# A change to a kernel

A Trainium2 kernel in raw Bass. Each change is traced through the code before it is run; then its result is given, and at the end why.

## The inputs

From the reference program:

~~~python
D_MODEL = 1024
BATCH = 1
SEQ = 256
DEPTH = 2
GRID_W = 64
CTX_LEN = 256
N_MIXERS = 2
N_ATTN_LAYERS = (DEPTH + N_MIXERS - 1) // N_MIXERS
N_RET_LAYERS = DEPTH // N_MIXERS
HEAD_DIM = 64
N_HEADS = D_MODEL // HEAD_DIM
N_KV_HEADS = N_HEADS // 4
GQA_GROUP = N_HEADS // N_KV_HEADS
WINDOW = 128
ATTN_BLOCK = 128
ATTN_PROJ = (N_HEADS + 2 * N_KV_HEADS) * HEAD_DIM
RET_HEADS = D_MODEL // 256
RET_QK_DIM = D_MODEL // RET_HEADS
RET_V_DIM = 2 * D_MODEL // RET_HEADS
RET_VWIDTH = 2 * D_MODEL
RET_CHUNK = 128
RET_PROJ = 2 * D_MODEL + 2 * RET_VWIDTH
D_FF = -(-8 * D_MODEL // (3 * 256)) * 256
ROPE_BASE = 10000.0
EPS = 1e-6
NEG_INF = -1e30
CHUNK = 64
WIN_CHUNKS = WINDOW // CHUNK
BAND = (WIN_CHUNKS + 1) * CHUNK
ATTN_WIDTH = D_MODEL // 2
N_Q_HEADS = ATTN_WIDTH // HEAD_DIM
N_KV_HEADS_2 = N_Q_HEADS // 4
KV_WIDTH = N_KV_HEADS_2 * HEAD_DIM
LRU_WIDTH = D_MODEL
LRU_BLOCKS = 16
LRU_BLOCK = LRU_WIDTH // LRU_BLOCKS
CONV_WIDTH = 4
LRU_C = 8.0
N_MEM = 256
def setup_inputs(seed=0):
    out = dict(first_inputs(seed))
    for name, value in second_inputs(seed + 1).items():
        if name != "x":
            out[name + "_2"] = value
    return out
def setup_inputs(seed=0):
    import zlib
    import numpy as np
    out = dict(_drawn_inputs(seed))
    spreads = {}
    factors = {'norm1_g': 6.348,
     'norm2_g': 5.336,
     'attn_q_norm': 8.0,
     'attn_k_norm': 8.0,
     'attn_sink': 8.0,
     'ret_gn_g': 8.0,
     'gate_bias_2': 3.754,
     'attn_sinks_2': 200.0,
     'lru_ba_2': 64.0,
     'lru_bx_2': 200.0,
     'mem_norm_2': 8.0,
     'ffn1_norm_2': 8.0,
     'w_attn_out_2': 12.498,
     'conv_w_2': 7.709,
     'conv_b_2': 64.0,
     'lru_wa_2': 8.0,
     'lru_wx_2': 24.435,
     'lru_lambda_2': 8.0,
     'ffn2_norm_2': 8.0,
     'w_lru_out_2': 2.852}
    for name, (base, spread) in spreads.items():
        noise = np.random.default_rng([zlib.crc32(name.encode()), seed]).standard_normal(out[name].shape)
        drawn = base * np.exp(spread * noise) if base else spread * noise
        out[name] = jnp.asarray(drawn.astype(out[name].dtype))
    for name, factor in factors.items():
        out[name] = (out[name] * factor).astype(out[name].dtype)
    return out
~~~

## The kernel

This version passes the check below. Parts that the changes do not touch are left out, as marked.

~~~python
from contextlib import ExitStack
import numpy as np
import concourse.bass as bass
from concourse import mybir
F32 = mybir.dt.float32
F32R = mybir.dt.float32r
ALU = mybir.AluOpType
ACT = mybir.ActivationFunctionType
P = 128
D = 1024
DC = D // P
S = 256
FF = 2816
FC = FF // P
COLS = 256
KCH = 4
SLOTS = 4
# ... lines 18 to 20 left out
HEADS, HD, GROUP = 16, 64, 4
RH, RQ, RV = 4, 256, 512
WH = 8
MH = 4
# ... lines 25 to 27 left out
def shape_constants():
    tok = np.arange(S)
# ... lines 30 to 60 left out
    at, width = {}, 0
    for name, a in parts.items():
        at[name] = (width, a.shape[1])
        width += a.shape[1]
    return np.concatenate([np.asarray(a, np.float32) for a in parts.values()], axis=1), at
class Job:
    def __init__(self, unit_chunks, ends, iters, acts_from=0):
        self.unit_chunks = unit_chunks
        self.ends = ends
        self.iters = iters
        self.body = len(unit_chunks)
        self.per = len(ends)
        self.unit0 = self.block0 = self.unit_step = self.block_step = self.load0 = 0
        assert self.body % SLOTS == 0 and self.per % 2 == 0
    def unit(self, l, it, p):
        return self.unit0 + p + it * self.body + (l * self.unit_step if self.unit_step else 0)
    def split(self, l, it, p):
        return self.unit(l, it, p) - self.unit0 + self.split0
    def block(self, l, it, b):
        return self.block0 + b + it * self.per + (l * self.block_step if self.block_step else 0)
    def taken(self, l, it, b):
        return self.block(l, it, b) + 3
    def done(self, l=None):
        return self.taken(l, self.iters - 1, self.per - 1)
    def loaded(self, l, it, p):
        return 16 * (self.load0 // SLOTS + p // SLOTS + 1) + it * (16 * self.body // SLOTS) \
            + (l * (16 * self.unit_step // SLOTS) if self.unit_step else 0)
def columns(k_chunks, n):
    per_block = [KCH] * (k_chunks // KCH) + ([k_chunks % KCH] if k_chunks % KCH else [])
    blocks = 2
    while len(per_block) * blocks % SLOTS:
# ... lines 92 to 105 stand in the diff
        "attn_out": columns(4, D), "lru_out": two(D), "mem_out": columns(4, D), "w_out": two(D),
        "gub": two(2 * FF), "dnb": columns(FC, D),
    }
    u = b = 0
    for name in FIRST + SECOND:
        if name == SECOND[0]:
            u2, b2 = u, b
        jobs[name].unit0, jobs[name].block0 = u, b
        u += jobs[name].iters * jobs[name].body
        if name not in ADA:
            b += jobs[name].iters * jobs[name].per
# ... lines 117 to 128 stand in the diff
    JOBS[name].split0 = JOBS[name].unit0 - unsplit_before(name)
    JOBS[name].load0 = JOBS[name].unit0 - ringed_before(name)
def job_before(name):
    order = FIRST + SECOND
    return order[order.index(name) - 1] if name != order[0] else None
LOWS1, LOWS2 = ("rg", "gu1"), ("gua", "gub")
# ... lines 135 to 151 left out
SIDE = ("ada0b", "ada1")
def side_unit(k):
    first = JOBS[SIDE[0]]
# ... lines 155 to 170 stand in the diff
        turns[2 * t] = g
    assert max(turns) < 4 * HEADS
    return turns
SIDE_TURNS = side_turns()
ITEMS0, ITEMS_WIN, ITEMS_MEM = 4 * HEADS, 2 * WH, 2 * MH
PAIRS0, PAIRS_WIN, PAIRS_MEM = HEADS // 2, WH // 2, MH
# ... lines 177 to 191 left out
    first = [5 if n in BOTH else 4 for n in SQUARED1]
# ... lines 193 to 195 left out
def build(nc, a, out, const_at):
    J = JOBS
    st = ExitStack()
    with st:
        def sb(name, shape, dt=F32, on=st):
            return on.enter_context(nc.sbuf_tensor(name, shape, dt))
        def sem(name):
            return st.enter_context(nc.semaphore(name))
        with ExitStack() as on:
            ring = sb("ring", [P, 3 * SLOTS, KCH, COLS], F32, on)
        raw = sb("raw", [P, SLOTS, KCH, COLS])
# ... lines 207 to 214 left out
        mod = sb("mod", [P, 2, 48, 2])
# ... lines 216 to 220 left out
        sel = sb("sel", [P, 32])
        slopes = sb("slopes", [P, WH])
        c_act = sb("c_act", [P, 16])
        std = sb("std", [P, S])
# ... lines 225 to 241 left out
        gstd = sb("gstd", [P, 2])
        def arena(*parts):
            with ExitStack() as on:
# ... lines 245 to 250 stand in the diff
            ("c_pad", [P, DC, 62], F32), ("extra", [P, EXTRA, KCH, COLS], F32))
        (qk, v_tok, k_dup, _, sq_b, sd_b, rot_b, headsum, headback, partner, cos_a, sin_a) = arena(
            ("qk", [P, 10, 2 * S], F32), ("v_tok", [P, 4, 256], F32), ("k_dup", [P, 4, 2 * S], F32),
# ... lines 254 to 274 left out
        ahead, behind, since = tabs[:, 0], tabs[:, 1], tabs[:, 2]
# ... lines 276 to 285 left out
        acc = st.enter_context(nc.psum_tensor("acc", [P, 2, 2, 512], F32))
        wk = st.enter_context(nc.psum_tensor("wk", [P, 4, 512], F32))
        sc_ps = [wk[:, 0], wk[:, 1]]
        pt_ps = [wk[:, 2], acc[:, 0, 1]]
        o_ps = [wk[:, 3], acc[:, 1, 1]]
        ro_ps = [[wk[:, 2], wk[:, 3]], [acc[:, 1, 0], acc[:, 1, 1]]]
        lru_ps = [acc[:, 0], acc[:, 1], wk[:, 0:2], wk[:, 2:4]]
# ... lines 293 to 299 stand in the diff
        acc_free = sem("acc_free")
        x_done = sem("x_done")
        in_x, in_c, in_m = sem("in_x"), sem("in_c"), sem("in_m")
# ... lines 303 to 309 left out
        ada_taken, ada_sum, mod_ok, gain_ok = sem("ada_taken"), sem("ada_sum"), sem("mod_ok"), sem("gain_ok")
# ... lines 311 to 317 left out
        s_ok, m_raw, m_ok, p_ok, den_ok, rec_ok, pn_ok, t_ok, pt_ok = [sem(k) for k in (
            "s_ok", "m_raw", "m_ok", "p_ok", "den_ok", "rec_ok", "pn_ok", "t_ok", "pt_ok")]
        o_ok, o_hi_ok, o_done = sem("o_ok"), sem("o_hi_ok"), sem("o_done")
# ... lines 321 to 336 left out
        fin_t, stored = sem("fin_t"), sem("stored")
        fin_y, fin_sum, fin_std, fin_rec = sem("fin_y"), sem("fin_sum"), sem("fin_std"), sem("fin_rec")
        fin_ok = [sem("fin_ok_0"), sem("fin_ok_1")]
# ... lines 340 to 351 stand in the diff
        def chunks(w, k0, nk):
            return w[k0 * P:(k0 + nk) * P, :].rearrange("(k p) n -> p k n", p=P)
        def heads_first():
# ... lines 355 to 413 left out
        fin_ps = [[wk[:, 0], wk[:, 1]], [wk[:, 2], wk[:, 3]]]
        fin_rows = xT[:, :, S:2 * S]
        block = st.enter_context(nc.Block())
        @block.sync
        def _(sp):
            def stream(name, src, l=None):
# ... lines 420 to 426 stand in the diff
                            sp.wait_ge(units_used, job.unit(l, it, p) + 1)
                        elif held and name in ADA:
                            sp.wait_ge(lo_done, J[held].split(l, J[held].iters - 1, J[held].body - SLOTS + p) + SLOTS + 1)
                        elif held:
                            sp.wait_ge(lo_done, job.split(l, it, p) + 1)
                        s = src(l, it, p)
                        slot = raw[:, p % SLOTS]
                        dst = slot[:, 0:s.shape[1], :] if s.shape[2] == COLS else \
                            slot[:, 0:2, :].rearrange("p k n -> p (k n)").rearrange("p (c j) -> p c j", j=64)
                        sp.dma_start(dst, s).then_inc(load[p % SLOTS], 16)
                before = job_before(name)
                if job.iters == 1:
                    one(0)
                elif before is None or (before in ADA) != (name in ADA):
                    one(0, before)
                    with sp.Fori(1, job.iters) as it:
                        one(it)
                else:
                    with sp.Fori(0, job.iters) as it:
                        one(it)
            def plain(w, k_chunks, col0=0, n=None):
                per = -(-k_chunks // KCH)
                n = n or w.shape[-1]
                def src(l, it, p):
                    m = w if l is None else w[l]
                    b, u = divmod(p, per)
                    blocks = 2
                    while per * blocks % SLOTS:
                        blocks += 2
                    k0 = u * KCH
                    view = chunks(m, k0, min(KCH, k_chunks - k0))[:, :, col0:col0 + n]
                    wide = view[:, :, bass.ts(it, blocks * COLS)]
                    return wide[:, :, b * COLS:(b + 1) * COLS]
                return src
            def wide(w, col0, n):
                def src(l, it, p):
                    m = w if l is None else w[l]
                    u, b = divmod(p, 2)
                    return chunks(m, u * KCH, KCH)[:, :, col0:col0 + n][:, :, bass.ts(it, 2 * COLS)][:, :, b * COLS:(b + 1) * COLS]
# ... lines 466 to 480 stand in the diff
                    m = (gate, up)[b] if l is None else (gate, up)[b][l]
                    return chunks(m, u * KCH, KCH)[:, :, bass.ts(it, COLS)]
                return src
            sp.dma_start(ident[:, :], const("ident")).then_inc(in_prm0, 16)
            sp.dma_start(prm_rows[0:96, 0, :], a["ada_b"].rearrange("l (r f) -> (l r) f", f=P)).then_inc(in_prm0, 16)
            sp.dma_start(prm_rows[96:104, 0, :], a["c"].rearrange("l (r f) -> (l r) f", f=P)).then_inc(in_prm0, 16)
            sp.dma_start(prm_rows[104:112, 0, :], a["c_ctx"].rearrange("(r f) -> r f", f=P)).then_inc(in_prm0, 16)
            sp.dma_start(prm_rows[112:128, 0, :], a["norm1_g"].rearrange("l (r f) -> (l r) f", f=P)).then_inc(in_prm0, 16)
            first_units = plain(a["ada_w"][0], DC, 0, 2 * D)
            for k in range(4 * SLOTS):
                sp.dma_start(first_unit(k), first_units(None, k // SLOTS, k % SLOTS)).then_inc(ada_load[k], 16)
            wqkv = a["attn_w_qkv"][0]
# ... lines 493 to 503 stand in the diff
            stream("rq", plain(wr, DC, 0, D))
            stream("rk", plain(wr, DC, D, D))
            stream("rv", wide(wr, 2 * D, 2 * D))
            stream("rg", plain(wr, DC, 4 * D, 2 * D))
            stream("rwo", plain(a["ret_w_o"][0], 16))
# ... lines 509 to 535 left out
            for r in range(2):
                sp.wait_ge(fin_ok[r], 2)
                sp.dma_start(out[0, r * P:(r + 1) * P, :], rows[:, r * D:(r + 1) * D]).then_inc(stored, 16)
            sp.wait_ge(stored, 32)
        @block.gpsimd
        def _(pool):
            def tokens(dst, src, s):
                for r in range(2):
                    pool.dma_start(dst[:, r * D:(r + 1) * D], src[0, r * P:(r + 1) * P, :]).then_inc(s, 16)
# ... lines 545 to 547 left out
            pool.dma_start(sel[:, :], const("sel")).then_inc(in_ones, 16)
            for l in range(LAYERS2):
                at = 0
                for name, n in (("gate_bias_2", 24), ("conv_w_2", 32), ("ffn1_norm_2", 8), ("mix_norm_2", 8), ("conv_b_2", 8),
                                ("lru_ba_2", 8), ("lru_bx_2", 8), ("lru_lambda_2", 8), ("mem_norm_2", 8), ("ffn2_norm_2", 8)):
                    src = a[name][l].rearrange("w (r f) -> (w r) f", f=P) if name == "conv_w_2" else \
                        a[name][l].rearrange("(r f) -> r f", f=P)
                    pool.dma_start(prm_rows[at:at + n, 1 + l, :], src).then_inc(in_prm, 16)
# ... lines 556 to 588 left out
            pool.wait_ge(acc_free, J["dn0"].done())
# ... lines 590 to 605 left out
            for l in range(LAYERS2):
# ... lines 607 to 609 left out
                first, _, _ = attn_base("second", l)
                for h in range(WH):
# ... lines 612 to 616 left out
                    if h >= 4:
                        pool.wait_ge(m_raw, first + 4 * ((h - 4) // 2) + 4)
# ... lines 619 to 628 left out
        def _(pe):
            def unit_ready(job, l, it, p):
                pe.wait_ge(lo_done, job.split(l, it, p) + SLOTS + 1)
# ... lines 632 to 638 stand in the diff
                    for p in range(start, job.body):
                        b, u = divmod(p, per)
                        if u == 0 and free and isinstance(it, int) and it == 0:
                            pe.wait_ge(acc_free, free[b])
                        elif u == 0:
                            slot_free(job, l, it, b)
                        if needs:
                            pe.wait_ge(*needs(u, b))
# ... lines 647 to 660 left out
                        else:
                            t = tok if not callable(tok) else tok(b)
                            for cb in range(2):
                                o = acc[:, b % 2, cb, 0:t.stop - t.start] if merged is None else acc[:, b % 2, cb, :]
                                for k in range(nk):
# ... lines 666 to 668 left out
                                    if scaled is not None and isinstance(it, int) and cb == 0 and b == 0 and kk % 2 == 0:
                                        pe.wait_ge(y_ok_c, scaled + kk // 2 + 1)
# ... lines 671 to 681 left out
                        mm.then_inc(units_used, 1)
# ... lines 683 to 686 left out
                if isinstance(normed, tuple):
                    slot_free(job, l, 0, 0)
                    for half in range(2):
                        t = slice(half * S, half * S + S)
                        for p in range(per):
                            if not half:
                                unit_ready(job, l, 0, p)
                            for cb in range(2):
                                for k in range(KCH):
                                    if cb == 0:
                                        pe.wait_ge(h_ok, normed[half] + p * KCH + k + 1)
# ... lines 698 to 702 left out
                            if half:
                                mm.then_inc(units_used, 1)
                    one(0, per)
                    with pe.Fori(1, job.iters) as it:
                        one(it)
# ... lines 708 to 713 stand in the diff
                    with pe.Fori(1, job.iters) as it:
                        one(it)
                elif job.iters == 1:
                    one(0)
                elif free:
# ... lines 719 to 724 left out
            def wide_product(name, l, it, tiles, banks, free):
                job = J[name]
                for u in range(2):
                    unit_ready(job, l, it, 2 * u + 1)
                    for n, r in enumerate(tiles):
                        if u == 0 and free[n]:
                            pe.wait_ge(acc_free, free[n])
# ... lines 732 to 736 left out
                    mm.then_inc(units_used, 2)
            def rv_product():
                job = J["rv"]
                for it in range(job.iters):
                    if it == 0:
                        free = [job.block(None, 0, 0) + 1, None, job.block(None, 0, 1) + 1, None]
                    elif it == 1:
                        free = [None] * 4
                    else:
                        free = [job.taken(None, it - 2, 0), None, job.taken(None, it - 2, 1), None]
                    wide_product("rv", None, it, range(4), rv_ps[it % 2], free)
            def modulation(landed, u, row, bank, first):
# ... lines 749 to 751 left out
                mm.then_inc(units_used, 1)
            def first_modulation(n):
                pe.wait_ge(ada_load[n], 16)
                modulation(first_unit(n), n % 2, n // 2 * 2, side_bank(1), n == 0)
            def side_modulation(k):
                g = group_of(k)
# ... lines 758 to 766 stand in the diff
                for h in range(2):
                    mm = pe.matmul(o[:, h], ada_s[:, at, h * P:(h + 1) * P], sel[:, 0:2 * n].rearrange("p (i w) -> p i w", w=2),
                                   start=True, stop=True)
                return mm
            def both_sums(name):
                pe.wait_ge(both_ok, pooled_both(name, 2))
                for half in range(2):
                    t = slice(half * S, half * S + S)
                    pe.wait_ge(sqb_ok, squared_before(name, None) + 4 + half)
                    for n, src in enumerate((sq_total[:, t], act_buf[:, 0, t], act_buf[:, 1, t])):
# ... lines 777 to 784 left out
            def norm(n, half, l=None):
                pe.wait_ge(sq_ok, n + 1 if l is None else 3 + l)
                src, dst = normed_in(n, half), norm_sums(n, half)
# ... lines 788 to 790 left out
            def turn_in(src, s, banks):
                pe.wait_ge(s, 32)
                for g in range(4):
# ... lines 794 to 797 left out
                    dst = banks[g].rearrange("p (c t) -> p c t", c=2)
# ... lines 799 to 803 left out
            def attention(which, blocks, l=None, beside=None, turns={}):
                first, pair0, _ = attn_base(which, l)
                again = which != "first"
                steps = 2 * len(blocks)
                for s in attn_steps(blocks):
                    if s < steps:
                        gs, _ = blocks[s // 2]
                        if s or again:
                            pe.wait_ge(m_raw, first + 2 * s)
# ... lines 813 to 818 left out
                    if 0 <= t < steps:
                        gs, _ = blocks[t // 2]
                        for n, G in enumerate(gs):
# ... lines 822 to 825 left out
                            for c in range(G["nk"] // P):
                                mm = pe.transpose(pt_ps[n][:, c * P:(c + 1) * P], G["probs"][:, j % PROBS, c * P:(c + 1) * P], ident[:, :])
                            if j in turns:
                                g = turns[j]
                                blocks_g = (SIDE_GROUPS[g][1] - SIDE_GROUPS[g][0]) // 2
                                pe.wait_ge(ada_taken, g + 2)
                                mm = turn_modulations(1 + g, blocks_g, pt_ps[n][:, S:S + 4 * blocks_g])
                            mm.then_inc(t_ok, 1)
                    q = block_at(s, O_LAG, blocks)
                    if q is not None:
                        gs, _ = blocks[q]
                        pe.wait_ge(pt_ok, first + 4 * q + 4)
                        for G in gs:
                            if G["pair"] >= 2 or again:
                                pe.wait_ge(o_done, pair0 + G["pair"] - 1)
                        tiles = gs[0]["nk"] // P
                        for c in range(tiles):
                            for n, G in enumerate(gs):
# ... lines 844 to 851 stand in the diff
            def turn_parameters(dst, tiles):
                for t in tiles:
                    n = (P, CUR, CUR, PRM3)[t]
                    mm = pe.transpose(dst[:, t * P:t * P + n], prm_rows[0:n, t, :], ident[0:n, 0:n])
# ... lines 856 to 868 left out
            norm(0, 0)
            modulation_units(2)
            pe.wait_ge(x_done, X_START)
            norm(1, 1)
            modulation_units(3)
            pe.wait_ge(ada_taken, 1)
            turn_modulations(0, 8, wk[:, 0, 0:32]).then_inc(ada_sum, 1)
            both = slice(0, 2 * S)
            product("q0", tok=both, normed=(0, 8))
            pe.wait_ge(in_prm, 16 * PRM_DMAS)
            pe.wait_ge(mod_ok, 1)
            turn_parameters(wk[:, 0], range(1, 4))
            pe.wait_ge(prm_ok, 3)
            def head_sums(cs):
                pe.wait_ge(in_attn, 96)
                for c in cs:
                    pe.wait_ge(hsq, c + 1)
                    pe.matmul(wk[0:20, 0, :], headsum[:, c, :], sq_b[:, c % 2, :], start=(c == 0), stop=(c == 9)).then_inc(hss, 1)
# ... lines 887 to 890 left out
            for c in range(11):
                if c < 10:
                    if c >= 2:
                        pe.wait_ge(hn, c - 1)
                    pe.matmul(wk[:, 1 + c % 2, :], headback[:, HEAD_ORDER[c], :], sd_b[:, 0, :], start=True, stop=True).then_inc(hback, 1)
# ... lines 896 to 900 left out
                    pe.matmul(part_ps[b % 2][:, 0:S], partner[:, :], qk[:, HEAD_ORDER[b], 0:S], start=True, stop=True).then_inc(hperm, 1)
                beside_first(c - 11)
            pe.wait_ge(hqk, 10)
# ... lines 904 to 911 stand in the diff
            rv_product()
            product("rg", merged=h_all, free=[J["rv"].taken(None, 2, 0), J["rv"].taken(None, 2, 1)])
            def scores(h):
                pe.wait_ge(rope_ok, 8)
                pe.wait_ge(acc_free, J["rv"].done())
# ... lines 917 to 924 left out
            def values(h):
                pe.wait_ge(acc_free, J["rv"].done())
                pe.wait_ge(rp_ok, 2 * h + 2)
                if h == 1:
                    pe.wait_ge(acc_free, J["rg"].done())
# ... lines 930 to 936 left out
            def turn_y(h):
                if h:
                    pe.wait_ge(z_ok, h)
                else:
                    pe.wait_ge(acc_free, J["rg"].done())
# ... lines 942 to 959 left out
            for l in range(LAYERS2):
# ... lines 961 to 1003 left out
                def recurrence_out(i):
# ... lines 1005 to 1019 left out
                    if quarter == 3:
                        mm.then_inc(units_used, 1)
                recurrence_out(-1)
                attention("second", heads_second(), l, recurrence_out)
                _, pair0, _ = attn_base("second", l)
# ... lines 1025 to 1048 left out
            token_sums([sq_of[:, 1, 0, :], sq_of[:, 1, 1, :]], False, True).then_inc(fin_sum, 1)
            turn_rows(range(6, 8))
        @block.scalar
        def _(act):
# ... lines 1053 to 1059 stand in the diff
                act.wait_ge(zero_ok, 1 + l)
                src = raw[:, p, 0:2, :].rearrange("p k n -> p (k n)").rearrange("p (c j) -> p c j", j=64)
                dst = w_diag[:, p - 2, 0].rearrange("p (c j) -> p c j", j=P)
                act.copy(dst[0:64, :, 0:64], src[0:64])
                act.copy(dst[64:128, :, 64:128], src[64:128]).then_inc(hi_done, 1)
            def block_done(job, l, it, b):
                act.wait_ge(units_used, job.unit(l, it, job.ends[b]) + SLOTS + 1)
# ... lines 1067 to 1088 left out
            def rest(name, evac, l=None, table=None, between=(), first=LAG):
                job, late = J[name], evac[1] if isinstance(evac, tuple) else None
# ... lines 1091 to 1130 left out
            def deviations(n, half, shift=None, split_out=True, layer=0, between=None, then=None):
                t = slice(half * S, half * S + S)
                src = normed_in(n, half)
# ... lines 1134 to 1160 left out
            def pair_high(n, shift, layer=0, between=None, beside=None):
                for half in range(2):
                    if half and between:
                        between()
                    for c in range(DC):
                        act.wait_ge(nf_ok, (n + half) * 8 + c + 1)
                        act.activation(h_hi[:, c, half * S:half * S + S], normed_in(n + half, half)[:, c, :], ACT.Identity,
                                       bias=mod[:, layer, shift * 8 + c, half:half + 1]).then_inc(nh_ok, 1)
# ... lines 1169 to 1187 left out
            def attention(which, blocks, l=None, beside=None, turns={}):
# ... lines 1189 to 1191 left out
                for s in attn_steps(blocks):
# ... lines 1193 to 1195 left out
                    if s < steps:
                        gs, _ = blocks[s // 2]
# ... lines 1198 to 1208 left out
                    if 0 <= t < steps:
                        gs, _ = blocks[t // 2]
                        q, r = divmod(t, 2)
                        for n, G in enumerate(gs):
                            j = 2 * t + n
                            tiles = G["nk"] // P
                            act.wait_ge(t_ok, first + j + 1)
                            if q >= 2 or again:
# ... lines 1217 to 1223 stand in the diff
                    q = block_at(s, H_LAG, blocks)
                    if q is not None:
                        for _, o, hi, _ in blocks[q][1]:
# ... lines 1227 to 1233 stand in the diff
            def scaled_high(name, n, gain_col):
                def evac(l, it, b):
                    k = it * J[name].per + b
                    act.wait_ge(acc_free, J[name].taken(l, it, b))
                    if gain_col is not None:
# ... lines 1239 to 1246 left out
            def q0(l, it, b):
                act.copy(qk[:, bass.ts(it, 4), :][:, 2 * b:2 * b + 2, :], acc[:, b % 2]).then_inc(acc_free, 1)
            def kv0(l, it, b):
                if b == 0:
                    act.copy(qk[:, 8:10, :], acc[:, 0]).then_inc(acc_free, 1)
# ... lines 1252 to 1254 left out
            def gate_up(name, T, n0):
                def evac(l, it, b):
# ... lines 1257 to 1261 left out
                    else:
                        act.wait_ge(acc_free, J[name].taken(l, it, 1))
                        act.copy(hid_hi[:, bass.ts(it, 2), :], act_buf[:]).then_inc(hid_hi_ok, 1)
                return evac
            def gate_up_merged(name, n0, scaled):
                buf, up = act_buf[:, :, 0:S], act_buf[:, :, S:2 * S]
                def evac(l, it, b):
                    n = n0 + it + (l * 22 if l is not None else 0)
                    if b == 0:
                        act.wait_ge(hid_ok, n)
                        act.copy(buf, acc[:, 0, :, S:2 * S]).then_inc(low_ok, 1)
                    else:
                        act.copy(up, acc[:, 1, :, S:2 * S]).then_inc(low_ok, 1)
# ... lines 1275 to 1279 left out
                def late(l, it):
                    n = n0 + it + (l * 22 if l is not None else 0)
                    act.wait_ge(gm_ok, n - 10)
                    act.copy(hid_hi[:, bass.ts(it, 2), 0:S], buf).then_inc(hid_hi_ok, 1)
# ... lines 1284 to 1295 left out
            def rv(l, it, b):
                act.wait_ge(rope_ok, 8)
                src = (acc[:, 0], acc[:, 1], wk[:, 0:2], wk[:, 2:4])[2 * (it % 2) + b]
                act.copy(r_v[:, 2 * b:2 * b + 2, it * 2 * COLS:(it + 1) * 2 * COLS], src).then_inc(acc_free, 1)
            def rg(l, it, b):
                dst = lambda: r_g[:, bass.ts(it, 4), :][:, 2 * b:2 * b + 2, :]
                act.copy(dst(), acc[:, b % 2, :, S:2 * S]).then_inc(low_ok, 1)
                act.wait_ge(acc_free, J["rg"].taken(l, it, b))
                dst = dst()
# ... lines 1305 to 1319 left out
            def kvlru(l, it, b):
                if b == 0:
                    act.copy(v_T[:], acc[:, 0, 0, 0:S]).then_inc(acc_free, 1)
# ... lines 1323 to 1327 left out
                else:
                    dst, bias = (R, BA) if b < 4 else (GI, BX)
# ... lines 1330 to 1334 left out
            def q_e(l, it, b):
                act.copy(q_2[:, 2 * b:2 * b + 2, :], acc[:, b, :, 0:S]).then_inc(acc_free, 1)
            def cq_e(l, it, b):
                act.copy(cq_2[:, 2 * b:2 * b + 2, :], acc[:, b, :, 0:S]).then_inc(acc_free, 1)
            def mem_out(l, it, b):
                act.wait_ge(mg_ok, 1 + b + l * 4)
                act.copy(h_hi[:, 2 * b:2 * b + 2, S:2 * S], gates[:, 2 * b:2 * b + 2, :]).then_inc(mgh_ok, 1)
# ... lines 1342 to 1345 left out
            act.copy(c_pad[:, :, 30:32], c_act[:].rearrange("p (w k) -> p k w", w=2)).then_inc(c_wide_ok, 1)
# ... lines 1347 to 1355 left out
            for c in range(10):
                if c == 8:
                    tail("kv0", kv0)
                act.wait_ge(acc_free, J["kv0"].taken(None, 0, 0) if c >= 8 else J["q0"].done())
# ... lines 1360 to 1364 left out
            act.activation(sd_b[0:20, 0, :], wk[0:20, 0, :], ACT.Sqrt, bias=eps[0:20, 0:1], scale=1.0 / HD).then_inc(hstd, 1)
            act.preload_act_table(ACT.Exp)
            for i in range(-SIDE_START - 1, 0):
                beside_first(i)
                c = {-7: 0, -5: 1}.get(i)
                if c is not None:
                    act.wait_ge(hqk, c + 1)
                    for g in range(2):
                        for half in range(2):
                            act.copy(k_dup[64 * half:64 * half + 64, 2 * c + g, :], qk[64 * g:64 * g + 64, 8 + c, :]).then_inc(kd_ok, 1)
# ... lines 1375 to 1388 stand in the diff
            pair_deviations(4, 0, 1, lambda: step("rq", None, None, 0, 3))
            rest("rq", rope(0, False), first=4)
            head("rk", None, "rq", rope(0, False))
            rest("rk", rope(4, True))
            head("rv", None, "rk", rope(4, True))
# ... lines 1394 to 1405 left out
            def z_high(h):
                act.wait_ge(z_ok, h + 1)
                act.copy(z_hi[:, 4 * h:4 * h + 4, :], act_buf[:].rearrange("p a (b t) -> p (a b) t", b=2)).then_inc(zh_ok, 1)
# ... lines 1409 to 1515 left out
        def _(dve):
            def split(job, l, it, p):
                s, nk = p % SLOTS, job.unit_chunks[p]
                dve.wait_ge(hi_done, job.split(l, it, p) + 1)
                dve.tensor_tensor(w_lo[:, s, 0:nk, :], raw[:, s, 0:nk, :], w_hi[:, s, 0:nk, :], ALU.subtract).then_inc(lo_done, 1)
            def split_diag(job, l, p):
                src = raw[:, p, 0:2, :].rearrange("p k n -> p (k n)").rearrange("p (c j) -> p c j", j=64)
# ... lines 1523 to 1550 left out
            def rest(name, evac, l=None, between=(), first=LAG):
                job, late = J[name], evac[1] if isinstance(evac, tuple) else None
# ... lines 1553 to 1617 left out
            def attention(which, blocks, l=None, beside=None):
                first, pair0, _ = attn_base(which, l)
                again = which != "first"
                steps = 2 * len(blocks)
                for s in attn_steps(blocks):
                    if s < steps:
                        gs, _ = blocks[s // 2]
# ... lines 1625 to 1645 left out
                    if 0 <= t < steps:
                        gs, _ = blocks[t // 2]
# ... lines 1648 to 1725 left out
            def residual2_last(name, factor, bpi):
                plain = residual2_merged(name, factor, bpi, None, None)
# ... lines 1728 to 1735 left out
            def gate_up_merged(name, n0, scaled):
# ... lines 1737 to 1751 left out
                def late(l, it):
# ... lines 1753 to 1798 left out
            def modulations(n, layer, src, c0, c1):
                dve.tensor_tensor(mod[:, layer, c0:c1, :], src, prm[:, 0, 48 * layer + c0:48 * layer + c1].unsqueeze(2)
                                  .broadcast_to((P, c1 - c0, 2)), ALU.add).then_inc(mod_ok, 1)
                dve.wait_ge(mod_ok, n)
                for k, norm_g in ((0, prm[:, 0, NORM1 + 8 * layer:NORM1 + 8 * layer + 8]), (1, prm[:, 3, NORM2 + 8 * layer:NORM2 + 8 * layer + 8])):
                    if c0 <= 8 + 24 * k < c1:
                        dve.scalar_tensor_tensor(gain[:, layer, k], mod[:, layer, 8 + 24 * k:16 + 24 * k, :], 1.0,
                                                 norm_g.unsqueeze(2).broadcast_to((P, DC, 2)), ALU.add, ALU.mult).then_inc(gain_ok, 1)
                dve.wait_ge(gain_ok, (1, 2, 4)[n - 1])
# ... lines 1808 to 1835 left out
            dve.tensor_copy(prm[:, 3, 0:PRM3], wk[:, 0, 3 * P:3 * P + PRM3]).then_inc(prm_ok, 1)
# ... lines 1837 to 1885 left out
            lam = soft[:, 8:24].rearrange("p (l n) -> p l n", l=2)
            dve.tensor_scalar(lam_s[:, :, 0, :], lam, -8.0, None, ALU.mult)
            chained(dve.tensor_scalar(lam_s[:, :, 1, :], lam, -16.0, None, ALU.mult))
# ... lines 1889 to 1900 stand in the diff
            dve.wait_ge(in_rope, 32)
            rest("rq", rope(0, r_q), first=4)
            head("rk", None, "rq", rope(0, r_q))
            rest("rk", rope(4, r_k))
            head("rv", None, "rk", rope(4, r_k))
# ... lines 1906 to 1925 left out
            rg = add_high("rg", four(r_g))
# ... lines 1927 to 1982 left out
            for l in range(LAYERS2):
# ... lines 1984 to 2008 left out
                def conv(g, w):
                    if w == 0:
                        dve.wait_ge(acc_free, J["xr"].taken(l, g, 1))
                    for i in range(4):
                        c, before = 4 * g + i, 16 * g + 4 * (w - 1) + i + 1 + l * 32
                        src, tap = XR[:, c, 1 + w:1 + w + S], cur[:, CONV_W + 8 * w + c:CONV_W + 8 * w + c + 1]
# ... lines 2015 to 2119 left out
        data = table if name == "shape_constants" else np.ascontiguousarray(inputs[name])
# ... lines 2121 to 2126 left out
~~~

## The check

Each version is built for the chip and then run in the instruction-level simulator with its race detector on. The run must end, and the outputs must be finite and agree with the reference within bounds. A version can fail by a data race, a semaphore race, a deadlock, NaN or inf, wrong values, a read of memory that it has not written, or a refusal by the build. The simulator fills memory that was never written with NaN and refuses most reads of bytes that still belong to an earlier tile.

## Change 1, to the kernel above

~~~diff
--- before.py
+++ after.py
@@ -92,14 +92,14 @@
         blocks += 2
     units = per_block * blocks
     return Job(units, [len(per_block) * (b + 1) - 1 for b in range(blocks)], n // COLS // blocks)
-FIRST = ["ada0a", "q0", "kv0", "ada0b", "ada1", "wo0", "gu0", "dn0", "rq", "rk", "rv", "rg", "rwo", "gu1", "dn1"]
+FIRST = ["ada0a", "q0", "kv0", "ada0b", "ada1", "wo0", "ada1b", "gu0", "dn0", "rq", "rk", "rv", "rg", "rwo", "gu1", "dn1"]
 SECOND = ["gua", "dna", "memk", "memv", "xr", "yr", "q", "kvlru", "gates", "cq", "lru_out", "attn_out",
           "mem_out", "w_out", "gub", "dnb"]
 def plan():
     two = lambda n: columns(DC, n)
     jobs = {
         "ada0a": two(2 * D), "ada0b": two(4 * D), "q0": two(D), "kv0": two(512), "wo0": two(D), "gu0": two(2 * FF), "dn0": columns(FC, D),
-        "ada1": two(6 * D), "rq": two(D), "rk": two(D), "rv": Job([KCH] * 4, [3, 3], 4), "rg": two(2 * D), "rwo": columns(16, D),
+        "ada1": two(4 * D), "ada1b": two(2 * D), "rq": two(D), "rk": two(D), "rv": Job([KCH] * 4, [3, 3], 4), "rg": two(2 * D), "rwo": columns(16, D),
         "gu1": two(2 * FF), "dn1": columns(FC, D),
         "gua": two(2 * FF), "dna": columns(FC, D), "memk": two(512), "memv": Job([KCH] * 4, [3, 3], 1), "xr": two(D), "yr": two(D),
         "gates": two(3 * D), "kvlru": Job([4, 4, 2, 2], [1, 1, 2, 2, 3, 3], 1), "q": two(512), "cq": two(512),
@@ -117,12 +117,13 @@
     for name in SECOND:
         jobs[name].unit_step, jobs[name].block_step = u - u2, b - b2
     return jobs
-ADA = ("ada0a", "ada0b", "ada1")
+ADA = ("ada0a", "ada0b", "ada1", "ada1b")
 JOBS = plan()
 def unsplit_before(name):
     return sum(J.iters * J.body for n, J in JOBS.items() if n in ADA and J.unit0 < JOBS[name].unit0)
 EXTRA = 5
-RING = EXTRA + 3 * SLOTS
+RING = 3 * SLOTS
+TAIL, LATE = 60, 64
 def ringed_before(name):
     return sum(J.iters * J.body for n, J in JOBS.items() if n in ADA and J.unit0 < JOBS[name].unit0)
 for name in JOBS:
@@ -155,16 +156,27 @@
     name = SIDE[0] if k < first.body * first.iters else SIDE[1]
     k -= 0 if name == SIDE[0] else first.body * first.iters
     return name, k // JOBS[name].body, k % JOBS[name].body
-SIDE_UNITS = sum(JOBS[n].body * JOBS[n].iters for n in SIDE)
+SIDE_UNITS = sum(JOBS[n].body * JOBS[n].iters for n in SIDE + ("ada1b",))
 SIDE_START = 10
 def side_step(k):
-    return k * 9 // 10 - SIDE_START
-SIDE_GROUPS = [(0, 32), (32, 64), (64, 80)]
+    return k * 12 // 10 - SIDE_START
+def side_place(k):
+    if k < EXTRA or TAIL <= k < LATE:
+        return "extra", k % TAIL
+    if k >= LATE:
+        return ("late", k - LATE) if k < LATE + 15 else ("extra", EXTRA - 1)
+    return "ring", (k - EXTRA) % RING
+def side_landing(k):
+    where = lambda j: side_place(j)[1] + (EXTRA if side_place(j)[0] == "ring" else 0)
+    n = where(k)
+    return n, 16 * ((n < 4 * SLOTS) + sum(where(j) == n for j in range(k + 1)))
+SIDE_GROUPS = [(0, 32), (32, 56), (56, 80)]
 def group_of(k):
     return [g for g, (k0, k1) in enumerate(SIDE_GROUPS) if k0 <= k < k1][0]
 def side_turns():
     turns = {}
-    for g, (_, k1) in enumerate(SIDE_GROUPS):
+    for g, (_, k1) in enumerate(SIDE_GROUPS[:2]):
+        k1 = min(k1, TAIL)
         t = -(-side_step(k1 - 1) // 2)
         while t % 4 < 2:
             t += 1
@@ -245,6 +257,7 @@
                 return [sb(n, s, d, on) for n, s, d in parts]
         hid_all = arena(("hid_all", [P, 2, FC, 2 * S], F32R))[0]
         hid_hi, hid_lo = hid_all[:, 0], hid_all[:, 1]
+        late = arena(("late", [P, 15, KCH, COLS], F32))[0]
         nf, nf_c, rows_c, prm_rows, ada_in, _, ada_s, c_pad, extra = arena(
             ("nf", [P, DC, S], F32), ("nf_c", [P, DC, S], F32), ("rows_c", [P, 2 * D], F32), ("prm_rows", [P, 4, P], F32),
             ("ada_in", [P, 2 * SLOTS, KCH, COLS], F32), ("ada_skip", [P, 592], F32), ("ada_s", [P, 4, COLS], F32),
@@ -293,7 +306,7 @@
         rv_ps = [[acc[:, n // 2, n % 2] for n in range(4)], [wk[:, n] for n in range(4)]]
         ry_ps = [[acc[:, 0, 0], acc[:, 0, 1]]] * (RH - 1) + [[wk[:, 0], wk[:, 1]]]
         load = [sem(f"load{k}") for k in range(SLOTS)]
-        ada_load = [sem(f"ada_load{k}") for k in range(RING)]
+        ada_load = [sem(f"ada_load{k}") for k in range(4 * SLOTS + 1)]
         hi_done = sem("hi_done")
         lo_done = sem("lo_done")
         units_used = sem("units_used")
@@ -340,12 +353,10 @@
         def first_unit(k):
             return ring[:, SLOTS + k] if k < 2 * SLOTS else ada_in[:, k - 2 * SLOTS]
         def side_slot(k):
-            n = k % RING
-            return extra[:, n] if n < EXTRA else ring[:, n - EXTRA]
-        def side_landed(k):
-            return 16 * (k // RING + 1 + (k % RING < 4 * SLOTS))
+            tile, n = side_place(k)
+            return {"extra": extra, "ring": ring, "late": late}[tile][:, n]
         def side_bank(g):
-            return acc[:, g % 2, 0, 0:COLS]
+            return wk[:, 1, 0:COLS] if g == 2 else acc[:, g, 0, 0:COLS]
         def const(name):
             o, n = const_at[name]
             return a["shape_constants"][:, o:o + n]
@@ -420,7 +431,7 @@
                 job = J[name]
                 def one(it, after=name):
                     for p in range(job.body):
-                        held = after if p < SLOTS else name
+                        held = after if p < SLOTS and name != "gu0" else name
                         if held in ADA and name == "q0":
                             held = None
                         if held in ADA:
@@ -466,15 +477,34 @@
                 return src
             def side_stream(src):
                 kv, first = J["kv0"], J[SIDE[0]].unit0
-                for k in range(EXTRA, SIDE_UNITS):
+                for k in range(EXTRA, LATE):
                     name, it, p = side_unit(k)
-                    if k < EXTRA + SLOTS:
-                        sp.wait_ge(lo_done, kv.split(None, kv.iters - 1, k - EXTRA) + SLOTS + 1)
-                    elif k < RING:
-                        sp.wait_ge(units_used, kv.unit(None, kv.iters - 1, (k - EXTRA) % SLOTS) + SLOTS + 1)
+                    tile, n = side_place(k)
+                    if tile == "extra":
+                        sp.wait_ge(units_used, first + n + SLOTS + 1)
+                    elif k < EXTRA + SLOTS:
+                        sp.wait_ge(lo_done, kv.split(None, kv.iters - 1, n) + SLOTS + 1)
+                    elif k < EXTRA + RING:
+                        sp.wait_ge(units_used, kv.unit(None, kv.iters - 1, n % SLOTS) + SLOTS + 1)
                     else:
                         sp.wait_ge(units_used, first + k - RING + SLOTS + 1)
-                    sp.dma_start(side_slot(k), src[name](None, it, p)).then_inc(ada_load[k % RING], 16)
+                    load_side(src, k)
+            def load_side(src, k):
+                name, it, p = side_unit(k)
+                sp.dma_start(side_slot(k), src[name](None, it, p)).then_inc(ada_load[side_landing(k)[0]], 16)
+            def beside_wo0(src, side):
+                job = J["wo0"]
+                for n in range(job.body * job.iters):
+                    if n < SLOTS:
+                        sp.wait_ge(units_used, J[SIDE[0]].unit0 + TAIL + SLOTS)
+                    else:
+                        sp.wait_ge(lo_done, job.split(None, 0, n) + 1)
+                    sp.dma_start(raw[:, n % SLOTS], src(None, n // job.body, n % job.body)).then_inc(load[n % SLOTS], 16)
+                    if n >= SLOTS:
+                        if n == SLOTS:
+                            sp.wait_ge(o_done, PAIRS0)
+                        for k in range(LATE + 4 * (n - SLOTS), min(LATE + 4 * (n - SLOTS) + 4, SIDE_UNITS)):
+                            load_side(side, k)
             def gate_up(gate, up):
                 def src(l, it, p):
                     b, u = divmod(p, 2)
@@ -493,11 +523,10 @@
             stream("q0", plain(wqkv, DC, 0, D))
             side = {"ada0b": plain(a["ada_w"][0], DC, 2 * D, 4 * D), "ada1": plain(a["ada_w"][1], DC)}
             for k in range(EXTRA):
-                name, it, p = side_unit(k)
-                sp.dma_start(side_slot(k), side[name](None, it, p)).then_inc(ada_load[k], 16)
+                load_side(side, k)
             stream("kv0", plain(wqkv, DC, D, 512))
             side_stream(side)
-            stream("wo0", plain(a["attn_w_o"][0], DC))
+            beside_wo0(plain(a["attn_w_o"][0], DC), side)
             stream("gu0", gate_up(a["ffn_w_in"][0][:, 0:FF], a["ffn_w_in"][0][:, FF:2 * FF]))
             stream("dn0", plain(a["ffn_w_out"][0], FC))
             wr = a["ret_w_qkvg"][0]
@@ -632,7 +661,8 @@
             def slot_free(job, l, it, b):
                 pe.wait_ge(acc_free, job.block(l, it, b) + 1)
             def product(name, l=None, hi=h_hi, lo=h_lo, tok=slice(0, S), rows_of=None, needs=None, normed=None, squared=False,
-                        after=None, scaled=None, sums=None, merged=None, free=None):
+                        after=None, scaled=None, sums=None, merged=None, free=None,
+                        sums_after=None):
                 job = J[name]
                 per = job.body // job.per
                 def one(it, start=0):
@@ -708,6 +738,8 @@
                 elif squared:
                     for it in range(job.iters):
                         one(it)
+                    if sums_after:
+                        sums_after()
                     both_sums(name) if name in BOTH else pooled_sum(name)
                 elif sums:
                     one(0)
@@ -758,9 +790,10 @@
                 n = k - SIDE_GROUPS[g][0]
                 if n == 0:
                     pe.wait_ge(acc_free, J["kv0"].done())
-                    if g >= 1:
-                        pe.wait_ge(ada_taken, g)
-                pe.wait_ge(ada_load[k % RING], side_landed(k))
+                    if g == 2:
+                        pe.wait_ge(m_raw, ITEMS0)
+                sem_k, landed = side_landing(k)
+                pe.wait_ge(ada_load[sem_k], landed)
                 modulation(side_slot(k), n % 2, n // 2 * 2, side_bank(g), n == 0)
             def turn_modulations(at, n, dst):
                 o = dst.rearrange("p (i h w) -> p h i w", h=2, w=2)
@@ -844,8 +877,11 @@
                                 mm = pe.matmul(G["out"], G["v"][c], G["probs_t"][:, 2 * (q % 2) + n, c, :], start=(c == 0),
                                                stop=(c == tiles - 1), skip_group_check=True)
                         mm.then_inc(o_ok, 1)
+            def late_modulations(k0, k1):
+                for k in range(k0, k1):
+                    side_modulation(k)
             def beside_first(i):
-                for k in range(SIDE_UNITS):
+                for k in range(56):
                     if side_step(k) + 2 == i:
                         side_modulation(k)
             pe.wait_ge(in_prm0, 16 * 5)
@@ -904,8 +940,13 @@
             pe.wait_ge(kd_ok, 8)
             pe.wait_ge(acc_free, J["kv0"].done())
             attention("first", heads_first(), None, beside_first, SIDE_TURNS)
-            product("wo0", tok=both, needs=lambda u, b: (o_done, PAIRS0), squared=True)
+            for k in range(56, LATE):
+                side_modulation(k)
+            product("wo0", tok=both, needs=lambda u, b: (o_done, PAIRS0), squared=True, sums_after=lambda: late_modulations(LATE, 70))
+            late_modulations(70, SIDE_UNITS)
             product("gu0", tok=both, normed=(8 * 2, 8 * 3))
+            pe.wait_ge(ada_taken, 4)
+            turn_modulations(3, 12, wk[:, 0, 0:48]).then_inc(ada_sum, 1)
             product("dn0", hi=hid_hi, lo=hid_lo, tok=both, needs=lambda u, b: (hid_ok, min(2 * u + 2, 11)), squared=True)
             product("rq", normed=8 * 4)
             product("rk", tok=both, needs=lambda u, b: (h_ok, 8 * 6))
@@ -1053,7 +1094,8 @@
             def split(job, l, it, p):
                 s, nk = p % SLOTS, job.unit_chunks[p]
                 act.wait_ge(load[s], job.loaded(l, it, p))
-                act.wait_ge(units_used, job.unit(l, it, p) + 1)
+                behind = J["ada1b"].body * J["ada1b"].iters if job is J["gu0"] and isinstance(it, int) and it == 0 else 0
+                act.wait_ge(units_used, job.unit(l, it, p) + 1 - behind)
                 act.copy(w_hi[:, s, 0:nk, :], raw[:, s, 0:nk, :]).then_inc(hi_done, 1)
             def split_diag(job, l, p):
                 act.wait_ge(load[p], job.loaded(l, 0, p))
@@ -1217,7 +1259,7 @@
                                 act.wait_ge(o_ok, block0 + q - 1)
                             if j in turns:
                                 g = turns[j]
-                                c0, c1 = ((16, 48), (0, 32), (32, 48))[g]
+                                c0, c1 = ((16, 48), (0, 24))[g]
                                 act.copy(mod[:, min(g, 1), c0:c1, :], pt_ps[n][:, S:S + 2 * (c1 - c0)].rearrange("p (c w) -> p c w", w=2))
                             act.copy(G["probs_t"][:, 2 * (q % 2) + n, 0:tiles, r * P:(r + 1) * P],
                                      pt_ps[n][:, 0:tiles * P].rearrange("p (t q) -> p t q", q=P)).then_inc(pt_ok, 1)
@@ -1227,7 +1269,7 @@
                             act.wait_ge(o_ok, block0 + q + 1)
                             act.copy(hi, o).then_inc(o_hi_ok, 1)
             def beside_first(i):
-                for g, (_, k1) in enumerate(SIDE_GROUPS):
+                for g, (_, k1) in enumerate(SIDE_GROUPS[:2]):
                     if side_step(k1 - 1) + 3 == i:
                         act.wait_ge(units_used, J[SIDE[0]].unit0 + k1 + SLOTS)
                         act.copy(ada_s[:, 1 + g, :], side_bank(g)).then_inc(ada_taken, 1)
@@ -1375,14 +1417,18 @@
             attention("first", heads_first(), None, beside_first, SIDE_TURNS)
             act.wait_ge(soft_v, 1)
             act.activation(soft_e[:], soft_t[:], ACT.Exp).then_inc(soft_a, 1)
-            act.wait_ge(units_used, J["wo0"].unit0 + SLOTS)
+            act.wait_ge(units_used, J[SIDE[0]].unit0 + TAIL + SLOTS)
             head("wo0")
             rest("wo0", squared_both("wo0"), None, None, [lambda: None] * J["wo0"].iters)
             act.preload_act_table(ACT.Sqrt)
             head("gu0", None, "wo0", squared_both("wo0"))
             pair_deviations(2, 3)
+            act.wait_ge(units_used, J["gu0"].unit0 + SLOTS)
+            act.copy(ada_s[:, 3, :], side_bank(2)).then_inc(ada_taken, 1)
             rest("gu0", gate_up("gu0", 2 * S, 0), None, ACT.Silu)
             head("dn0", None, "gu0", gate_up("gu0", 2 * S, 0))
+            act.wait_ge(ada_sum, 2)
+            act.copy(mod[:, 1, 24:48, :], wk[:, 0, 0:48].rearrange("p (c w) -> p c w", w=2)).then_inc(ada_taken, 1)
             rest("dn0", squared_both("dn0"), None, None, [lambda: None] * J["dn0"].iters)
             act.preload_act_table(ACT.Sqrt)
             head("rq", None, "dn0", squared_both("dn0"))
@@ -1889,12 +1935,13 @@
             dve.wait_ge(pt_ok, ITEMS0)
             dve.wait_ge(units_used, J["ada1"].unit(None, J["ada1"].iters - 1, J["ada1"].body - 1) + SLOTS + 1)
             modulations(2, 0, mod[:, 0, 16:48, :], 16, 48)
-            modulations(3, 1, mod[:, 1], 0, 48)
             rest("wo0", residual("wo0", 0, 2))
             head("gu0", None, "wo0", residual("wo0", 0, 2))
             pair_norm(2, gain_at(0, 1), 3)
             rest("gu0", gate_up("gu0", 2 * S, 0))
             head("dn0", None, "gu0", gate_up("gu0", 2 * S, 0))
+            dve.wait_ge(ada_taken, 5)
+            modulations(3, 1, mod[:, 1], 0, 48)
             rest("dn0", residual("dn0", 0, 5))
             head("rq", None, "dn0", residual("dn0", 0, 5))
             pair_norm(4, gain_at(1, 0), 0, layer=1, between=lambda: step("rq", None, 0, 3))
~~~

### Trace

1. Hunks in order.
 - Job list: `ada1` shrinks to 4*D, new `ada1b` (2*D) sits after `wo0`; `RING` becomes 12; `TAIL, LATE = 60, 64`.
 - `side_place`/`side_landing`: tile and semaphore index per side unit; groups are (0,32), (32,56), (56,80).
 - New arena `late`, 15 slots; `ada_load` has 17 semaphores; `side_bank(2)` moves to `wk[:, 1, 0:COLS]`.
 - SP: `gu0` hold, new `side_stream`, `load_side`, `beside_wo0`.
 - PE: `sums_after`, `side_modulation` waits, late modulations, a turn into `wk[:, 0, 0:48]`.
 - ACT: `behind` in `split`, shorter turns, group 2 copies. DVE: `modulations(3...)` moves after `head("dn0")`.

2. Unit numbers. With 4 units per iteration, ada0a holds 0..15, q0 16..23, kv0 24..27, ada0b 28..59, ada1 60..91, wo0 92..99, ada1b 100..115, and gu0 starts at 116. Side units are 32+32+16 = 80. `side_unit(64)` gives `ada1`, it 8, p 0; `plain(a["ada_w"][1], DC)` covers all 6144 columns, so it 8..11 stays in bounds. PE runs 0..63, wo0, 64..79, gu0, and that matches the job order.

3. Do raw and the ring collide? `ring` is released before `raw` is allocated, so they share an address. Ring units are k = 5..59, and the last slots belong to 48..59. `beside_wo0` waits `J[SIDE[0]].unit0 + TAIL + SLOTS` = 28+60+4 = 92, which with the SLOTS offset means k = 59 is used. Ring reuse waits `first + k - RING + SLOTS + 1`, the earlier tenant of that slot. Units 60..63 go to extra 0..3 after `first + n + SLOTS + 1`, when k = n is used. These close.

4. Does `late` overwrite something live? It spans 15*4096 = 61440 bytes. In the nf arena, nf, nf_c and rows_c take 24576, prm_rows 2048 and ada_in 32768, giving 59392; with ada_skip (2368) `ada_s` starts at 61760. So `ada_s`, `c_pad` and `extra` lie beyond it. The attention arena is protected by `sp.wait_ge(o_done, PAIRS0)`. Late 0..5 (k = 64..69) cover nf, nf_c and rows_c; these are consumed by `sums_after` before `both_sums`, on which the normalisation depends. That placement is consistent. Whether an unseen line touches the rest is not printed.

5. Group 2 bank. The first matmul waits `m_raw, ITEMS0` before overwriting the `wk[:, 1]` scores bank. The accumulation stays open from k = 56 to 79, across wo0 and `both_sums`. The bank that `both_sums` writes is in omitted lines, so nothing is claimed there.

6. Group 2 counts. `ada_taken`: 1 for the first modulation, 2 and 3 for groups 0 and 1, then ACT's copy of `side_bank(2)` makes 4 and its mod copy makes 5. PE waits 4, DVE waits 5. ACT's copy waits 116+4 = 120, every unit before gu0. `ada_sum` reaches 2 with the second turn. Group 1 gives 12 blocks, 24 columns, (0, 24); group 2 gives 24..48. The counts agree.

7. `behind`. For gu0, it 0, p 0: 116+1-16 = 101, so 97 units are used and wo0's unit 96 is done, the previous tenant of w_hi slot 0. For it 1, 120+1 = 121 means unit 116 is done. The raw hold for p < 4 uses gu0's own split number, which excludes ADA units. No deadlock arises: the late loads are all issued while n = 4..7, waiting on splits of wo0 units 0..3, which need only PE modulations 60..63.

8. Semaphores of the late loads. `where = lambda j: side_place(j)[1] + (EXTRA if side_place(j)[0] == "ring" else 0)` gives late slot n the index n, the same as extra n for n < 5 and as ring n-5 for 5..14. Do two DMAs ever share one while both are in flight?
 - Late 5..14 (k = 69..78) follow ring units no later than k = 59, all used at units_used 92. Closed.
 - k = 64 follows k = 60 on `ada_load[0]`. Trip n = 4 waits for wo0 unit 0 to be split, and ACT's split waits 93, so k = 60 is used. Closed.
 - k = 65, 66, 67 are issued in the same trip. Their predecessors on semaphores 1, 2, 3 are k = 61, 62, 63. By `units_used`, split 0 shows only k = 60 and those before it used; `o_done` comes from attention, which PE finishes before units 56..63. DVE's wait for 96 would show them used only if it preceded its split of unit 0; DVE's `head("wo0")` is not printed, so that wait settles nothing here.

9. Index 4. k = 68 is late slot 4: n = 4, count 16*(1 + 2) = 48 (tenants 4 and 68). k = 79 is `("extra", EXTRA - 1)`: n = 4 again, count 64. SP issues k = 68 in trip n = 5 (64+4 .. 64+7) and k = 79 in trip n = 7 (64+12 .. 64+15). Between them are only `lo_done` waits for splits of wo0 units 2 and 3. PE first waits for k = 68 in `late_modulations(LATE, 70)`, after the wo0 products. Is there any line where k = 68's landing precedes k = 79's issue? None among the printed ones: the splits of wo0 units 2 and 3 wait for loads that SP issued before k = 68.

10. Consequence. PE's wait `ada_load[4] >= 48` starts from 32. Both DMAs can be adding increments, so the semaphore can reach 48 partly by k = 79 while late slot 4 is incomplete; whether PE's wait can see that depends also on what PE has waited for before it. The Trainium skill's DMA page says completion is not FIFO per issuing engine, that a transfer's engines finish independently, and that two in-flight DMAs on one semaphore let a wait pass early; it asks for one semaphore per in-flight slot. Issue order on SP does not close this.

11. Weighing. Buffer lifetimes, banks printed, column ranges and deadlock order close. The sharing of `ada_load[4]` by k = 68 and k = 79 stands, as no wait orders k = 68's landing before k = 79's issue. Simulated timing would probably land k = 68 first with right values, so a race detector rather than a value check would report it. The forecast is a semaphore race, with doubt over how the detector treats two DMAs from one queue and over the unseen `both_sums` bank.

Verdict before the run: it fails with a semaphore race (chance of passing: 32 in 100).

### Result

The version read memory that it had not written, or went out of bounds.

~~~text
RuntimeError: Attempt to read data for sbuf tensor ada_s (id: 56) accessed memory that's potentially conflicting with
  - hid_all (line 213, 
~~~

## Trying a fix

The message, cut after `(line 213, `, names a read of `ada_s` whose bytes conflict with `hid_all`; 56 is the id of `ada_s`. `hid_all` spans 90112 bytes of the arenas. `ada_s[:, 3]` starts at 61760 + 3072 = 64832, which is 19776 into `hid_lo`, so it lies in chunks 9 and 10, filled during `gu0`. The change lets ACT fill that row before `rest("gu0")`, but PE reads it in `turn_modulations(3, ...)` only after the whole `gu0` product. The read must precede `hid_all`'s first write. Turning before `product("gu0")` orders it without more space, whereas a new buffer needs an unprinted space total. `wk[:, 1]` is then free under the same `ada_taken` wait, and ACT can empty it at once. Other printed `ada_s` reads precede `gu0`.

~~~diff
--- before.py
+++ after.py
@@ -945,7 +945,7 @@
             product("wo0", tok=both, needs=lambda u, b: (o_done, PAIRS0), squared=True, sums_after=lambda: late_modulations(LATE, 70))
             late_modulations(70, SIDE_UNITS)
+            pe.wait_ge(ada_taken, 4)
+            turn_modulations(3, 12, wk[:, 1, 0:48]).then_inc(ada_sum, 1)
             product("gu0", tok=both, normed=(8 * 2, 8 * 3))
-            pe.wait_ge(ada_taken, 4)
-            turn_modulations(3, 12, wk[:, 0, 0:48]).then_inc(ada_sum, 1)
             product("dn0", hi=hid_hi, lo=hid_lo, tok=both, needs=lambda u, b: (hid_ok, min(2 * u + 2, 11)), squared=True)
             product("rq", normed=8 * 4)
@@ -1426,8 +1426,8 @@
             act.wait_ge(units_used, J["gu0"].unit0 + SLOTS)
             act.copy(ada_s[:, 3, :], side_bank(2)).then_inc(ada_taken, 1)
+            act.wait_ge(ada_sum, 2)
+            act.copy(mod[:, 1, 24:48, :], wk[:, 1, 0:48].rearrange("p (c w) -> p c w", w=2)).then_inc(ada_taken, 1)
             rest("gu0", gate_up("gu0", 2 * S, 0), None, ACT.Silu)
             head("dn0", None, "gu0", gate_up("gu0", 2 * S, 0))
-            act.wait_ge(ada_sum, 2)
-            act.copy(mod[:, 1, 24:48, :], wk[:, 0, 0:48].rearrange("p (c w) -> p c w", w=2)).then_inc(ada_taken, 1)
             rest("dn0", squared_both("dn0"), None, None, [lambda: None] * J["dn0"].iters)
             act.preload_act_table(ACT.Sqrt)
~~~

PE reads `ada_s[:, 3]` before it issues any `gu0` matmul, so every `hid_all` write comes later. The counts 4, 2 and 5 stay, and ACT's copy needs only 120 units, all before `gu0`. The new risk is a cycle if `pair_deviations(2, 3)` needed a `gu0` product, which is unlikely since that product consumes its output. The shared `ada_load[4]` and the unprinted bank of `both_sums` may still hide a second fault. Chance of passing: 71 in 100.

The patched version passed the check.

The pass confirms that the early turn cures the fault, with no cycle through `pair_deviations(2, 3)`; the patched version was not run on a chip. Neither the move to `wk[:, 1]` nor ACT's earlier copy was tested alone. "The read must precede `hid_all`'s first write" is too strict: by the bytes, coming before the write of `hid_lo` chunk 9 suffices. "120 units" is wrong: the value 120 that ACT waits for stands for 116 units used, because `units_used` runs `SLOTS` ahead. PE now starts `gu0` only after ACT has finished `pair_deviations(2, 3)`.

## Why change 1 failed

A row in overlaid memory lasts only until another tensor of that memory is written over it, so its last read has to be ordered before that write. The printed `arena` lists give the shared bytes. Before the change all three side groups were turned during attention, before any `hid_all` write. On a chip the late matmul would read hidden activations as modulation sums: harm by the code, not run.

The trace in hindsight. Step 4 asked only what `late` overwrites. It placed `ada_s` beyond `late`, but never set it against `hid_all`, another printed user of the arena. Step 6 then brought `ada_taken` and `ada_sum` to agreement and did not ask whether row 3 survives between the copy and the read, with all of `gu0` between. The printed shapes and the call order show it.

Step 11's "Buffer lifetimes ... close" was therefore false. The count of 48 in steps 9 and 10 is right, and no printed wait orders k = 68's landing before k = 79's issue on `ada_load[4]`. The patched version keeps that sharing and passed, so the sharing did not trip the check, and the forecast of a semaphore race was wrong for this check. The Trainium skill's DMA page still warns against two in-flight DMAs on one semaphore, and the simulator's pass settles nothing for a chip.

To carry over. When a change moves a read of an overlaid buffer past a later phase, compare that row's byte range with every tensor sharing the arena and written between its write and its new read, not only with the tensor that the change adds.
